# A change to a kernel

A Trainium2 kernel in raw Bass. Each change is traced through the code before it is run; then its result is given, and at the end why.

## The inputs

From the reference program:

~~~python
D_MODEL = 1024
BATCH = 1
SEQ = 1024
DEPTH = 1
D_MIX = D_MODEL
D_A = D_MIX // 2
D_B = D_MIX - D_A
CHUNK = 128
H_A = 4
HD_A = D_A // H_A
H_B = 4
HD_B = D_B // H_B
CONV_W = 31
D_FF = 4 * D_MODEL
IN_COLS = 2 * D_A + 2 * D_B
EPS = 1e-6
DEPTH_2 = 2
N_A_LAYERS = DEPTH_2 // 2
N_B_LAYERS = DEPTH_2 - N_A_LAYERS
QB = 128
DA_HEAD_DIM = 64
DA_HEADS = D_MODEL // (2 * DA_HEAD_DIM)
DA_QK = DA_HEADS * 2 * DA_HEAD_DIM
DA_V = DA_HEADS * 2 * DA_HEAD_DIM
DA_IN = 2 * DA_QK + DA_V + DA_V
LAMBDA_INIT = tuple(0.8 - 0.6 * math.exp(-0.3 * l) for l in range(N_A_LAYERS))
SB_HEAD_DIM = 64
SB_HEADS = D_MODEL // SB_HEAD_DIM
SB_W = SB_HEADS * SB_HEAD_DIM
SB_IN = SB_W + SB_W
ROPE_THETA = 500000.0
ROT_DIM = DA_HEAD_DIM // 4
RMS_EPS = 1e-6
_drawn_inputs = setup_inputs
def setup_inputs(seed=0):
    out = dict(first_inputs(seed))
    for name, value in second_inputs(seed + 1).items():
        if name != "x":
            out[name + "_2"] = value
    return out
def setup_inputs(seed=0):
    import zlib
    import numpy as np
    out = dict(_drawn_inputs(seed))
    spreads = {}
    factors = {'sgu_ln_g': 3.856,
     'sgu_ln_b': 8.0,
     'conv_ln_b': 4.939,
     'a_norm_2': 4.021,
     'a_q_norm_2': 8.0,
     'a_k_norm_2': 8.0,
     'a_lq1_2': 7.542,
     'a_lk1_2': 5.4,
     'a_lk2_2': 4.772,
     'a_subln_2': 6.245,
     'kv_norm_2': 7.005,
     'b_norm_2': 7.102}
    for name, (base, spread) in spreads.items():
        noise = np.random.default_rng([zlib.crc32(name.encode()), seed]).standard_normal(out[name].shape)
        drawn = base * np.exp(spread * noise) if base else spread * noise
        out[name] = __import__('jax').numpy.asarray(drawn.astype(out[name].dtype))
    for name, factor in factors.items():
        out[name] = (out[name] * factor).astype(out[name].dtype)
    return out
~~~

## The kernel

This version passes the check below. Parts that the changes do not touch are left out, as marked.

~~~python
import math
from contextlib import ExitStack
import concourse.bass as bass
from concourse import mybir
F32 = mybir.dt.float32
F16 = mybir.dt.float16
BF16 = mybir.dt.bfloat16
I32 = mybir.dt.int32
ALU = mybir.AluOpType
ACT = mybir.ActivationFunctionType
AX = mybir.AxisListType
P = 128
S = 1024
D = 1024
NT = S // P
EPS = 1e-6
# ... lines 17 to 31 left out
    def up(self, *key, by=1):
        self.n += by
        self.value[key] = self.n
        return self.sem, by
    def at(self, *key):
        return self.sem, self.value.get(key, 1)
    def last(self):
        return self.sem, self.n
class Nothing:
    def then_inc(self, sem, by):
        return self
# ... lines 43 to 45 left out
    def wait_ge(self, sem, value):
        if sem and self.passed.get(sem.name, 0) < value:
            self.passed[sem.name] = value
            if self.engine:
                self.engine.wait_ge(sem, value)
    def matmul(self, *a, **k):
        return self.engine.matmul(*a, **k) if self.engine else Nothing()
    def transpose(self, *a):
        return self.engine.transpose(*a) if self.engine else Nothing()
    def dma_start(self, *a):
        return self.engine.dma_start(*a) if self.engine else Nothing()
    def activation(self, *a, **k):
        return self.engine.activation(*a, **k) if self.engine else Nothing()
    def copy(self, *a):
        return self.engine.copy(*a) if self.engine else Nothing()
    def memset(self, *a):
        return self.engine.memset(*a) if self.engine else Nothing()
    def tensor_copy(self, *a):
        return self.engine.tensor_copy(*a) if self.engine else Nothing()
    def tensor_tensor(self, *a):
        return self.engine.tensor_tensor(*a) if self.engine else Nothing()
    def tensor_scalar(self, *a):
        return self.engine.tensor_scalar(*a) if self.engine else Nothing()
    def scalar_tensor_tensor(self, out, in0, scalar, in1, op0, op1):
        if not self.engine:
            return Nothing()
        return self.engine.scalar_tensor_tensor(out=out, in0=in0, scalar=scalar, in1=in1, op0=op0, op1=op1)
# ... lines 73 to 76 left out
    def tensor_reduce(self, *a, **k):
        return self.engine.tensor_reduce(*a, **k) if self.engine else Nothing()
    def reciprocal(self, *a):
        return self.engine.reciprocal(*a) if self.engine else Nothing()
# ... lines 81 to 89 left out
        self.turn, self.place, self.held, self.before, self.emptied = 0, {}, {}, {}, {}
    def again(self):
        self.turn, self.held = 0, {}
    def take(self, key, among=range(8)):
        i = among[self.turn % len(among)]
        self.turn += 1
        return self.take_at(key, i)
    def take_at(self, key, i):
        self.place[key], self.before[key] = i, self.held.get(i)
        self.held[i] = key
        return self.aps[i]
    def ap(self, key):
        return self.aps[self.place.get(key, 0)]
    def empty(self, keys, signal, *mark):
        up = signal.up(*mark)
        for key in keys:
            self.emptied[key] = signal.last()
        return up
    def free(self, key):
        return self.emptied.get(self.before[key], (None, 0))
# ... lines 110 to 130 left out
def block_kernel(nc, A):
    ctx = ExitStack()
    with ctx:
        def sb(name, shape, dt=F32):
            return ctx.enter_context(nc.sbuf_tensor(name, shape, dt))
        signals = {}
        def sig(name):
            if name not in signals:
                signals[name] = Signal(ctx.enter_context(nc.semaphore("s_" + name)))
            return signals[name]
        R0 = sb("R0", [P, 8192])
        R1 = sb("R1", [P, 8192])
        R2 = sb("R2", [P, 8192])
        R3 = sb("R3", [P, 4096 + 4 * (S + PAD)])
        RG = sb("RG", [P, 16384])
        WS = RG[:, 8192:16384]
        ident = sb("ident", [P, P])
        ones = sb("ones", [P, P])
        OV = sb("OV", [P, 2304])
# ... lines 150 to 155 left out
        sqb = OV[:, 1024:1536]
# ... lines 157 to 159 left out
        identb = sb("identb", [P, P], BF16)
        maskb = sb("maskb", [P, P], BF16)
        cols = sb("cols", [P, 60])
        PB = sb("PB", [P, 256])
        qg, kg, subln = PB[:, 0:64], PB[:, 64:128], PB[:, 128:256]
        lamt = sb("lamt", [P, 8])
# ... lines 166 to 173 stand in the diff
        orr = sb("orr", [P, 16])
        epst = sb("epst", [P, 1])
        PS = ctx.enter_context(nc.psum_tensor("PS", [P, 4096], F32))
        banks = Banks(PS)
# ... lines 178 to 184 stand in the diff
        def w_col(i, j):
            return col(72 + 3 * (i % 4) + j)
        def w_inv(i):
            return col(48 + i % 3)
        def w_scale(i, j=0):
            return col(51 + 2 * (i % 3) + j)
# ... lines 191 to 207 left out
        def view_kt(R):
            return R[:, 0:8192].rearrange("p (k n) -> p k n", k=8)
        def tokens4(a):
            return a.rearrange("p (t q) -> p t q", t=4)
        HT = R0[:, :].bitcast(F16).rearrange("p (t s k q) -> p t s k q", t=8, s=2, k=8)
# ... lines 213 to 224 left out
        def cols512(n):
            return slice(512 * n, 512 * n + 512)
# ... lines 227 to 239 left out
        V = R3[:, 0:4096].rearrange("p (t d) -> p t d", t=8)
# ... lines 241 to 248 left out
        FH = [R3[:, 4096 * i:4096 * i + 4096].bitcast(F16).rearrange("p (s k n) -> p s k n", s=2, k=4)
              for i in range(2)]
        pairs = cols[:, 0:16].rearrange("p (k o) -> p k o", k=8)
# ... lines 252 to 263 stand in the diff
        V2 = R2[:, :].bitcast(F16).rearrange("p (s t d) -> p s t d", s=2, t=8)
        Q2 = R3[:, 0:8192].bitcast(F16).rearrange("p (s k n) -> p s k n", s=2, k=8)
        EB = [WS[:, 1024 * i:1024 * i + 1024] for i in range(3)]
        EC = [WS[:, 3072 + 1025 * i:3072 + 1025 * i + 1025] for i in range(4)]
# ... lines 268 to 270 left out
        XB3 = view_kt(R1)
        OUT = [R3[:, 1024 * i:1024 * i + 1024] for i in range(8)]
        half_first = [(mi, n) for n in range(2) for mi in range(4)]
# ... lines 274 to 280 stand in the diff
        def down_order(c, n):
# ... lines 282 to 284 left out
        def tensor(e):
            full = sig("bank_full")
            def product_t(i, m, n, rhs, key):
                b = banks.take(key)
                e.wait_ge(*sig("weight").at(i))
                e.wait_ge(*banks.free(key))
                last = 3 if w_wide(i) else 7
                for k in range(last + 1):
                    for ws, hs in ((0, 0), (0, 1), (1, 0)):
                        mm = e.matmul(b, w_half(i, ws)[:, k, 128 * m:128 * m + 128], rhs(k, n, hs),
                                      start=(k == 0 and ws + hs == 0), stop=(k == last and ws == 1))
                mm.then_inc(*full.up(*key))
                last_product[i] = key
            def product_n(i, t, key):
# ... lines 299 to 301 left out
                for k in range(8):
                    for hs, ws in ((0, 0), (0, 1), (1, 0)):
                        mm = e.matmul(b, h_lhs(k, t, hs), w_half(i, ws)[:, k, :],
# ... lines 305 to 310 left out
            def sums(name, n, sq):
# ... lines 312 to 314 left out
                for t in range(4):
                    for k in range(2):
                        mm = e.matmul(b[:, t:t + 1], sq[:, k, 128 * t:128 * t + 128], ones[:, 0:1],
# ... lines 318 to 456 left out
            def qk_turn(u):
# ... lines 458 to 460 left out
                for h in range(4):
                    mm = e.transpose(b[:, 128 * h:128 * h + 128], qkb[:, u % 2, 128 * h:128 * h + 128], ident[:, :])
# ... lines 463 to 482 left out
            def turn(name, i, u, src16):
                both = i < 4
                if both:
                    b = [banks.take_at((name, u, 0), 4 + u % 2).bitcast(F16)]
                    b = [b[0][:, 0:512], b[0][:, 512:1024]]
                    e.wait_ge(*banks.free((name, u, 0)))
                else:
                    b = [banks.take_at((name, u, s), 4 + s).bitcast(F16) for s in range(2)]
                    e.wait_ge(*banks.free((name, u, 0)))
                    e.wait_ge(*banks.free((name, u, 1)))
                for s in range(2):
# ... lines 494 to 555 stand in the diff
                        spread("kv_norm_2", 0)
                    e.wait_ge(*sig("bank_dve").at("ot", 4 * n + 3, 1))
# ... lines 558 to 580 left out
            def gate_turn(i, among):
                for g in range(2):
# ... lines 583 to 585 left out
                    for k in range(4):
                        at = 512 * g + 128 * k
                        mm = e.transpose(b[:, 128 * k:128 * k + 128], GG[:, i, at:at + 128], ident[:, :])
# ... lines 589 to 639 left out
        def vector(e):
# ... lines 641 to 645 left out
            def power(inv, f, top, bits=14):
                e.tensor_scalar(inv, top, TINY, 2.0 ** -bits, ALU.max, ALU.mult).then_inc(*step.up())
                e.wait_ge(*step.last())
                e.tensor_scalar(inv.bitcast(I32), inv.bitcast(I32), EXPONENT, None,
                                ALU.bitwise_and).then_inc(*step.up())
                e.wait_ge(*step.last())
                return e.reciprocal(f, inv)
            def low_half(high, low, src, f):
                return e.scalar_tensor_tensor(low, src, f, high, ALU.mult, ALU.subtract)
# ... lines 655 to 667 left out
                e.tensor_tensor(w_scale(i, j), w_inv(i), inv, ALU.mult).then_inc(*sig("w_scale").up(i, j))
            def h_scale(i, norm):
                at = NORM[norm]
                scale(i, HINV[:, at:at + 1])
# ... lines 672 to 717 left out
            def bank_low(key, dst):
                e.wait_ge(*sig("bank_high").at(*key))
                e.scalar_tensor_tensor(dst, banks.ap(key), 2.0 ** -20, bank_high(key), ALU.mult,
                                       ALU.subtract).then_inc(*banks.empty([key], sig("bank_dve"), *key))
# ... lines 722 to 764 left out
            e.tensor_tensor_reduce(LB0[:, 256:320], LB0[:, 256:320], LB0[:, 320:384], 1.0, 0.0, ALU.mult, ALU.add,
                                   lamt[:, 1:2]).then_inc(*sig("lambda_sums").up())
            e.wait_ge(*sig("lambda_exp").at())
            e.tensor_scalar(lamt[:, 4:5], lamt[:, 3:4], -LAM0, None, ALU.add).then_inc(*step.up())
# ... lines 769 to 784 stand in the diff
                power(col(6 + j), col(118 + j), col(116 + j), 10).then_inc(*step.up())
                e.wait_ge(*step.last())
                e.tensor_scalar(g, g, col(118 + j), None, ALU.mult).then_inc(*sig("qk_gains").up(j))
            e.tensor_tensor(ssc, scl[:, 6:7], scl[:, 7:8], ALU.mult).then_inc(*sig("constants").up("ssc"))
# ... lines 789 to 796 left out
            def conv_first(m):
                e.wait_ge(*sig("glu").at(m, 1))
                e.tensor_scalar(MIX[:, 4 + m, :], G[:, m, 0:S], tap(0, m), gain("conv_b", m), ALU.mult,
                                ALU.add).then_inc(*sig("conv_dve").up(m, 0))
# ... lines 801 to 1023 left out
            def qk_low(u):
                key = ("qt", u)
                e.wait_ge(*sig("qk_high").at(u))
                e.tensor_tensor(qk_dst(u, 1), banks.ap(key).rearrange("p (h q) -> p h q", h=4), qk_dst(u, 0),
                                ALU.subtract).then_inc(*banks.empty([key], sig("bank_dve"), *key))
# ... lines 1029 to 1038 left out
            for c in range(2):
                for t in range(NT):
# ... lines 1041 to 1052 stand in the diff
                    h_scale(29, "a_norm_2")
            measure(30)
            convert(30)
            def turned_pair(name, i, u, dst16, out):
                b = banks.ap((name, u, 0)).bitcast(F16).rearrange("p (s j q) -> p s j q", s=2, j=4)[:, :, 0:i + 1, :]
                e.wait_ge(*full.at(name, u, 1))
                e.tensor_copy(dst16[:, :, 0:i + 1, :], b).then_inc(*banks.empty([(name, u, 0)], out, u))
            def turned_half(name, i, u, s, dst16, out):
                b = banks.ap((name, u, s)).bitcast(F16).rearrange("p (j q) -> p j q", j=8)[:, 0:i + 1, :]
                e.wait_ge(*full.at(name, u, s))
                e.tensor_copy(dst16[:, s, 0:i + 1, :], b).then_inc(*banks.empty([(name, u, s)], out, *((u,) if s else (u, 0))))
            def finish_tile(i):
# ... lines 1065 to 1068 left out
                e.tensor_tensor(o3, o3, r3, ALU.mult).then_inc(*step.up())
                e.wait_ge(*sig("gg_gain").at(i))
# ... lines 1071 to 1076 stand in the diff
                e.wait_ge(*(sig("o_gated_pool").at(i) if i < 4 or i == 7 else sig("o_gated_dve").at(i)))
                e.tensor_reduce(col(18 + i % 4), OO[:, 1024 * i:1024 * i + 1024], AX.X, ALU.max,
                                apply_absolute_value=True).then_inc(*step.up())
            def finish_end(bt4):
                e.wait_ge(*step.last())
# ... lines 1082 to 1143 stand in the diff
            for i in (4, 5, 6):
                finish_tile(i)
            for i in (7, 4, 5, 6):
                finish_top(i)
            finish_end(1)
# ... lines 1149 to 1155 stand in the diff
                        diagonal(("final_g", 1), ("kv_norm_2", 0), 0)
                        normalize("kv_norm_2", 0, X3, lambda k: SQ2[:, k, :])
# ... lines 1158 to 1261 left out
            for t in range(NT):
# ... lines 1263 to 1265 left out
                for c in range(2):
                    cc = col(96 + 2 * t + c)
                    e.wait_ge(*sig("weight").at(40 + c))
                    e.tensor_tensor(cc, w_inv(40 + c), col(63 + t), ALU.mult).then_inc(*sig("out_scale").up(t, c))
                    o = OUT[t][:, cols512(c)]
                    e.wait_ge(*full.at("xr", t, c))
                    e.wait_ge(*sig("bank_act").at("fo", t, c))
                    e.tensor_tensor(o, banks.ap(("xr", t, c)), o, ALU.add).then_inc(
                        *banks.empty([("xr", t, c)], sig("bank_dve"), "xr", t, c))
        def scalar(e):
            full = sig("bank_full")
            def convert(i):
                e.wait_ge(*sig("w_factor").at(i))
                j = {40: 39, 41: 37, 31: 28}.get(i, i - 3)
                if j >= 0:
# ... lines 1281 to 1288 stand in the diff
            def feed(i, use):
                if (i, use) in CONVERT:
                    convert(CONVERT[i, use])
            def squares(name, n, X, sq, *ready):
                for r in ready:
                    e.wait_ge(*r)
                e.activation(sq[:, 0:4, :], X[:, 0:4, cols512(n)], ACT.Square).then_inc(*sig("squares_act").up(name, n))
                e.wait_ge(*full.at("sums", name, n))
                e.wait_ge(*sig("constants").at("eps"))
                e.activation(st[:, 4 * n:4 * n + 4], banks.ap(("sums", name, n))[:, 0:4], ACT.Sqrt, bias=epst[:, 0:1],
                             scale=1.0 / D).then_inc(*banks.empty([("sums", name, n)], sig("root"), name, n))
# ... lines 1300 to 1305 left out
            def bank_high_act(key):
                e.wait_ge(*full.at(*key))
                e.activation(bank_high(key), banks.ap(key), ACT.Copy, scale=2.0 ** -20).then_inc(
                    *sig("bank_high").up(*key))
# ... lines 1310 to 1517 left out
            def spill():
                e.wait_ge(*sig("final_x").at(0, 7))
                e.wait_ge(*sig("final_x").at(1, 7))
                e.dma_start(xs, R1[:, :]).then_inc(*sig("spilled").up(by=16))
# ... lines 1522 to 1531 left out
            for c in range(2):
                for t in range(NT):
                    feed(26 + c, t + 1)
# ... lines 1535 to 1541 stand in the diff
                for c in range(2):
                    key = ("gg", t, c)
                    e.wait_ge(*full.at("gg", t, 1))
# ... lines 1545 to 1622 stand in the diff
                        normalize("kv_norm_2", 0, lambda k: SQ2[:, k, :], full.at("ao", 1, 3, 0))
                    feed(30 + c, 4 * n + mi + 1)
            for c in range(2):
                for z, (mi, n) in enumerate(half_first if c == 0 else tile_first):
# ... lines 1627 to 1714 left out
        def gpsimd(e):
# ... lines 1716 to 1775 left out
            def up(c):
                for z in range(8):
                    if c == 0 and z == 3:
                        normalize("norm2", 1, lambda k: SQ2n[:, k, :])
                    feed(UP[c], z + 1)
                e.wait_ge(*sig("ff_peak").at(c))
                across(col(121 + c % 2), col(112 + c % 2)).then_inc(*sig("ff_top").up(c))
# ... lines 1783 to 1821 left out
            for t in range(NT):
# ... lines 1823 to 1825 left out
                e.wait_ge(*sig("bank_act").at("gg", t, 1))
                e.tensor_tensor(gg, gg, subln.rearrange("p (o e) -> p o e", o=1).broadcast_to([P, 8, P]),
                                ALU.mult).then_inc(*sig("gg_gain").up(t))
            def finish_tile(i):
# ... lines 1830 to 1833 left out
                e.wait_ge(*sig("o_out").at(i, 1))
# ... lines 1835 to 1837 left out
                e.tensor_tensor(o, o, GG[:, i, :], ALU.mult).then_inc(*sig("o_gated_pool").up(i))
# ... lines 1839 to 1856 stand in the diff
            for n in range(2):
                for j, (c, mi) in enumerate([(c, mi) for c in range(2) for mi in range(4)]):
# ... lines 1859 to 1876 left out
            N = len(sb_units)
# ... lines 1878 to 1889 left out
        def sync(e):
# ... lines 1891 to 1896 left out
            for i in range(4):
                if i == 2:
                    load(0)
                e.dma_start(X0[:, 2 * i:2 * i + 2, :],
                            A["x"][0].rearrange("(t p) d -> p t d", p=P)[:, 2 * i:2 * i + 2, :]).then_inc(
# ... lines 1902 to 1908 stand in the diff
                load(i)
            e.wait_ge(*sig("bank_full").at("zb", 127))
# ... lines 1911 to 1916 left out
            for t in range(NT):
                for c in range(2):
                    e.wait_ge(*sig("bank_dve").at("xr", t, c))
                    e.dma_start(od[:, t, cols512(c)], OUT[t][:, cols512(c)]).then_inc(*sig("out").up(by=16))
# ... lines 1921 to 1928 stand in the diff
        def qk_dst(u, s):
            which, c, t = qk_units[u]
            return QT[:, t, s, 4 * c:4 * c + 4, :] if which == 0 else KTt[:, s, 4 * c:4 * c + 4, 128 * t:128 * t + 128]
# ... lines 1932 to 1938 left out
        def _(e):
            sync(Program(e))
        @block.scalar
        def _(e):
            scalar(Program(e))
        @block.vector
        def _(e):
            vector(Program(e))
        @block.gpsimd
        def _(e):
            gpsimd(Program(e))
        @block.tensor
        def _(e):
# ... lines 1952 to 1960 left out
    row, col = i[:, None], i[None, :]
# ... lines 1962 to 1989 left out
~~~

## The check

Each version is built for the chip and then run in the instruction-level simulator with its race detector on. The run must end, and the outputs must be finite and agree with the reference within bounds. A version can fail by a data race, a semaphore race, a deadlock, NaN or inf, wrong values, a read of memory that it has not written, or a refusal by the build. The simulator fills memory that was never written with NaN and refuses most reads of bytes that still belong to an earlier tile.

## Change 1, to the kernel above

~~~diff
--- before.py
+++ after.py
@@ -166,8 +166,8 @@
         st = sb("st", [P, 64])
         rs = sb("rs", [P, 64])
         dg = sb("dg", [P, 4, P])
-        mx = sb("mx", [P, 8])
-        ls = sb("ls", [P, 8])
+        mx = sb("mx", [P, 32])
+        ls = OV[:, 1792:1920]
         oss2 = sb("oss2", [P, 64])
         scl = sb("scl", [P, 128])
         oss = sb("oss", [P, 16])
@@ -178,7 +178,7 @@
         xs = nc.dram_tensor("xspill", [P, 8192], F32, kind="Internal").ap()
         xs2 = nc.dram_tensor("xspill2", [P, 8192], F32, kind="Internal").ap()
         HINV = scl[:, 0:6]
-        ssc, osc, wsc, ainv = scl[:, 14:15], scl[:, 15:17], lamt[:, 6:8], scl[:, 17:18]
+        ssc = scl[:, 14:15]
         ksc, zsc, nsc, vsc = (scl[:, 6 + 2 * i:8 + 2 * i] for i in range(4))
         def col(i, n=1):
             return scl[:, i:i + n]
@@ -252,12 +252,11 @@
         SQF = [SQ2n, SQ1]
         QT = R2[:, :].bitcast(F16).rearrange("p (t s k q) -> p t s k q", t=8, s=2, k=8)
         KTt = R3[:, 0:8192].bitcast(F16).rearrange("p (s k n) -> p s k n", s=2, k=8)
-        VV = R1[:, :].bitcast(F16).rearrange("p (s t d) -> p s t d", s=2, t=8)
+        VV = view_kt(R1)
         GG = R0[:, :].rearrange("p (t d) -> p t d", t=8)
-        EA = [WS[:, 1024 * i:1024 * i + 1024] for i in range(3)]
-        E2 = [WS[:, 3072 + 1024 * i:4096 + 1024 * i] for i in range(4)]
-        AD = [a.bitcast(F16).rearrange("p (s n) -> p s n", s=2) for a in E2]
-        AT = [a.bitcast(F16).rearrange("p (s j q) -> p s j q", s=2, j=8) for a in (OV[:, 0:1024], WS[:, 7168:8192])]
+        EA = [WS[:, 1024 * i:1024 * i + 1024] for i in range(4)]
+        E2 = [WS[:, 4096 + 1024 * i:5120 + 1024 * i] for i in range(3)]
+        AT = [OV[:, 0:1024], WS[:, 7168:8192]]
         OO = R2
         X3 = view_kt(R3)
         K2 = R1[:, :].bitcast(F16).rearrange("p (s k n) -> p s k n", s=2, k=8)
@@ -274,7 +273,25 @@
         tile_first = [(mi, n) for mi in range(4) for n in range(2)]
         q_units = [(c, t) for c in range(2) for t in range(4)] + [(c, t) for c in range(2) for t in range(4, 8)]
         qk_units = [(0, c, t) for c, t in q_units] + [(1, c, t) for c in range(2) for t in range(NT)]
-        da_units = [(i, h) for i in range(NT) for h in range(8)]
+        da_groups = [(i, range(h, h + n)) for i in range(NT) for n in [(4, 2, 1, 1, 1, 1, 1, 1)[i]]
+                     for h in range(0, 8, n)]
+        da_first = sum(i < 4 for i, _ in da_groups)
+        def da_bank(u, c):
+            if u < da_first:
+                return 2 * (u % 3) + c
+            return 2 * ((da_first + 2 * (u - da_first) + c) % 3)
+        def da_width(u):
+            i, hs = da_groups[u]
+            return len(hs) * 128 * (i + 1)
+        def da_scores(u, c):
+            b = da_bank(u, c)
+            return PS[:, 512 * b:512 * b + da_width(u)]
+        def da_scale(u, c, x=0):
+            return 8 * (u % 4) + c * len(da_groups[u][1]) + x
+        def halves(n):
+            return [(s, 512 * s, min(512, n - 512 * s)) for s in range((n + 511) // 512)]
+        def l_sum(c, i, h, n=1):
+            return ls[:, 64 * c + 8 * i + h:64 * c + 8 * i + h + n]
         sb_units = [(i, h) for i in range(NT) for h in range(16)]
         def width(i):
             return 128 * (i + 1)
@@ -494,62 +511,75 @@
                     for j in range(i + 1):
                         mm = e.transpose(b[s][:, 128 * j:128 * j + 128], src16[:, s, 128 * j:128 * j + 128], identh)
                     mm.then_inc(*full.up(name, u, s))
-            def finish_turn(bt4, among):
-                for t in range(4):
-                    i = 4 * bt4 + t
-                    for g in range(2):
-                        b = banks.take(("ot", i, g), among)
-                        e.wait_ge(*sig("o_gated_pool").at(i) if bt4 == 0 or t == 3 else sig("o_gated_dve").at(i))
-                        e.wait_ge(*banks.free(("ot", i, g)))
-                        for k in range(4):
-                            at = 1024 * i + 512 * g + 128 * k
-                            mm = e.transpose(b[:, 128 * k:128 * k + 128], OO[:, at:at + 128], ident[:, :])
-                        mm.then_inc(*full.up("ot", i, g))
+            def finish_turn(i, g, bank):
+                b = banks.take_at(("ot", i, g), bank)
+                e.wait_ge(*sig("o_gated_pool").at(i) if i < 4 or i == 7 else sig("o_gated_dve").at(i))
+                e.wait_ge(*banks.free(("ot", i, g)))
+                for k in range(4):
+                    at = 1024 * i + 512 * g + 128 * k
+                    mm = e.transpose(b[:, 128 * k:128 * k + 128], OO[:, at:at + 128], ident[:, :])
+                mm.then_inc(*full.up("ot", i, g))
             e.wait_ge(*sig("constants").at("mask_q"))
             e.wait_ge(*sig("constants").at("identh"))
             e.wait_ge(*sig("bank_dve").at("qt", 31))
-            N = len(da_units)
-            for u in range(N + 4):
+            def scores(u):
+                i, hs = da_groups[u]
+                w = width(i)
+                for c in range(2):
+                    for q in range(0, da_width(u), 512):
+                        banks.take_at(("za", u, c, q), da_bank(u, c) + q // 512)
+                        e.wait_ge(*banks.free(("za", u, c, q)))
+                for x, h in enumerate(hs):
+                    z = [da_scores(u, c)[:, w * x:w * x + w] for c in range(2)]
+                    for q in range(0, w, 512):
+                        n = min(512, w - q)
+                        for a, b in ((0, 0), (0, 1), (1, 0)):
+                            for c in range(2):
+                                pr = slice(64 * c, 64 * c + 64)
+                                e.matmul(z[c][:, q:q + n], QT[pr, i, a, h, :], KTt[pr, b, h, q:q + n],
+                                         start=(a + b == 0), stop=(a == 1))
+                    mm = [e.matmul(z[c][:, w - 128:w], identb[:, :], maskb[:, :], start=False, stop=True,
+                                   skip_group_check=True) for c in range(2)]
+                for c in range(2):
+                    mm[c].then_inc(*full.up("za", u, c))
+            def turn_a(v, part):
+                if 0 <= v < N and part < len(halves(da_width(v))):
+                    s, at, n = halves(da_width(v))[part]
+                    b = banks.take_at(("ta", v, s), 6)
+                    e.wait_ge(*sig("joined_a").at(v))
+                    e.wait_ge(*banks.free(("ta", v, s)))
+                    for x in range(0, n, 128):
+                        mm = e.transpose(b[:, x:x + 128], EA[v % 4][:, at + x:at + x + 128], ident[:, :])
+                    mm.then_inc(*full.up("ta", v, s))
+            N = len(da_groups)
+            for u in range(N + 3):
+                turn_a(u - 2, 0)
                 if u < N:
-                    i, h = da_units[u]
-                    w = width(i)
-                    for c in range(2):
-                        pr = slice(64 * c, 64 * c + 64)
-                        for q in range(0, w, 512):
-                            n = min(512, w - q)
-                            z = banks.take_at(("za", u, c, q), 2 * c + q // 512)
-                            e.wait_ge(*banks.free(("za", u, c, q)))
-                            for a, b in ((0, 0), (0, 1), (1, 0)):
-                                e.matmul(z[:, 0:n], QT[pr, i, a, h, :], KTt[pr, b, h, q:q + n],
-                                         start=(a + b == 0), stop=(a == 1))
-                        e.matmul(z[:, n - 128:n], identb[:, :], maskb[:, :], start=False, stop=True,
-                                 skip_group_check=True).then_inc(*full.up("za", u, c))
-                if u >= 4:
-                    i, h = da_units[u - 4]
-                    g, at = h // 4, AT[(u - 4) % 2]
-                    if h % 4 == 0:
-                        bo = banks.take_at(("pva", i, g), 6 + g)
-                        e.wait_ge(*banks.free(("pva", i, g)))
-                        e.wait_ge(*sig("bank_dve").at("vv", 1, NT - 1))
-                    bo = banks.ap(("pva", i, g))
-                    e.wait_ge(*sig("turned_a_act").at(u - 4) if i < 4 and u % 2 == 0 else sig("turned_a_dve").at(u - 4))
-                    if i >= 4:
-                        e.wait_ge(*sig("turned_a_act").at(u - 4))
-                    for j in range(i + 1):
-                        for a, b in ((0, 0), (0, 1), (1, 0)):
-                            mm = e.matmul(bo[:, 128 * (h % 4):128 * (h % 4) + 128], at[:, a, j, :],
-                                          VV[:, b, j, 128 * h:128 * h + 128],
-                                          start=(j + a + b == 0), stop=(j == i and a == 1))
-                    mm.then_inc(*full.up("pva", i, h))
-                if 3 <= u < N + 3:
-                    e.wait_ge(*sig("split_a").at(u - 3))
-                    turn("ta", da_units[u - 3][0], u - 3, AD[(u - 3) % 4])
-                if u == 51:
-                    finish_turn(0, (4, 5))
+                    scores(u)
+                turn_a(u - 2, 1)
+                if u >= 3:
+                    v = u - 3
+                    i, hs = da_groups[v]
+                    for x, h in enumerate(hs):
+                        if h % 4 == 0:
+                            banks.take_at(("pva", i, h // 4), 7)
+                            e.wait_ge(*banks.free(("pva", i, h // 4)))
+                            e.wait_ge(*sig("bank_act").at("vv", 1, NT - 1))
+                        bo = banks.ap(("pva", i, h // 4))
+                        for j in range(i + 1):
+                            at = width(i) * x + 128 * j
+                            e.wait_ge(*sig("turned_a").at(v, at // 512))
+                            mm = e.matmul(bo[:, 128 * (h % 4):128 * (h % 4) + 128], AT[v % 2][:, at:at + 128],
+                                          VV[:, j, 128 * h:128 * h + 128], start=(j == 0), stop=(j == i))
+                    mm.then_inc(*full.up("pva", i, hs[-1]))
+                for x in {N: range(4), N + 1: range(4, 8)}.get(u, ()):
+                    finish_turn(x // 2, x % 2, x % 6)
             for n in range(2):
                 for j, (c, mi) in enumerate([(c, mi) for c in range(2) for mi in range(4)]):
                     if n == 0 and j == 4:
-                        finish_turn(1, range(8))
+                        for i in range(4, 8):
+                            finish_turn(i, 0, 2 * i - 8)
+                            finish_turn(i, 1, 2 * i - 7)
                     if n == 1 and j == 2:
                         sums("kv_norm_2", 0, SQ2)
                     if n == 1 and j == 4:
@@ -769,16 +799,6 @@
             e.wait_ge(*step.last())
             e.tensor_tensor(lamt[:, 5:6], lamt[:, 4:5], lamt[:, 2:3], ALU.subtract).then_inc(*step.up())
             e.wait_ge(*step.last())
-            e.tensor_scalar(wsc[:, 0:1], lamt[:, 5:6], -1.0, None, ALU.mult).then_inc(*step.up())
-            e.wait_ge(*step.last())
-            e.tensor_tensor(wsc[:, 1:2], lamt[:, 5:6], wsc[:, 0:1], ALU.max).then_inc(*step.up())
-            e.wait_ge(*step.last())
-            e.tensor_scalar(wsc[:, 1:2], wsc[:, 1:2], 1.0, None, ALU.add).then_inc(*step.up())
-            e.wait_ge(*step.last())
-            power(ainv, col(120), wsc[:, 1:2]).then_inc(*step.up())
-            e.wait_ge(*step.last())
-            e.tensor_tensor(wsc[:, 1:2], col(120), lamt[:, 5:6], ALU.mult)
-            e.tensor_copy(wsc[:, 0:1], col(120)).then_inc(*step.up())
             for g, j in ((qg, 0), (kg, 1)):
                 e.tensor_reduce(col(116 + j), g, AX.X, ALU.max, apply_absolute_value=True).then_inc(*step.up())
                 e.wait_ge(*step.last())
@@ -1041,12 +1061,8 @@
                     feed(26 + c, t + 1)
                     if (c, t) == (0, 0):
                         qk_low(31)
-                    bank_low(("vv", c, t), VV[:, 1, t, cols512(c)])
                     if t == 0:
-                        e.tensor_scalar(osc[:, c:c + 1], w_inv(26 + c), HINV[:, 3:4], 2.0 ** 20, ALU.mult,
-                                        ALU.mult).then_inc(*step.up())
-                        e.wait_ge(*step.last())
-                        e.tensor_tensor(osc[:, c:c + 1], osc[:, c:c + 1], ainv, ALU.mult).then_inc(*sig("osc").up(c))
+                        h_scale(26 + c, "a_norm_2")
             for t in range(NT):
                 if t == 0:
                     h_scale(28, "a_norm_2")
@@ -1071,6 +1087,12 @@
                 e.wait_ge(*step.last())
                 e.tensor_tensor(o, o, GG[:, i, :], ALU.mult).then_inc(*sig("o_gated_dve").up(i))
             def finish_start(bt4):
+                l1, m = l_sum(0, 4 * bt4, 0, 32), oss2[:, 32 * bt4:32 * bt4 + 32]
+                e.wait_ge(*sig("exp").at(da_first - 1 if bt4 == 0 else len(da_groups) - 1, 1))
+                e.tensor_tensor(l1, l1, l1, ALU.mult).then_inc(*step.up())
+                e.wait_ge(*step.last())
+                e.wait_ge(*sig("o_sum").at(4 * bt4 + 3, 1))
+                e.scalar_tensor_tensor(m, l1, EPS * P, m, ALU.mult, ALU.add).then_inc(*sig("o_mean").up(bt4))
                 e.wait_ge(*sig("o_root").at(bt4))
                 e.reciprocal(rs[:, 32:64], st[:, 32:64]).then_inc(*sig("o_rs").up(bt4))
             def finish_top(i):
@@ -1082,62 +1104,67 @@
                 e.tensor_reduce(col(123), col(18, 4), AX.X, ALU.max).then_inc(*sig("o_peak").up(bt4))
                 e.wait_ge(*sig("o_top").at(bt4))
                 power(col(61 + bt4), col(125 + bt4), col(124)).then_inc(*sig("o_factor").up(bt4))
-            def finish_low(bt4):
-                for i in range(4 * bt4, 4 * bt4 + 4):
-                    for g in range(2):
-                        key = ("ot", i, g)
-                        e.wait_ge(*sig("o_high").at(i, g))
-                        low_half(HT[:, i, 0, 4 * g:4 * g + 4, :], HT[:, i, 1, 4 * g:4 * g + 4, :],
-                                 banks.ap(key).rearrange("p (k q) -> p k q", k=4), col(125 + bt4)).then_inc(
-                            *banks.empty([key], sig("bank_dve"), *key))
-            N = len(da_units)
+            def finish_low(i, g):
+                key = ("ot", i, g)
+                e.wait_ge(*sig("o_high").at(i, g))
+                low_half(HT[:, i, 0, 4 * g:4 * g + 4, :], HT[:, i, 1, 4 * g:4 * g + 4, :],
+                         banks.ap(key).rearrange("p (k q) -> p k q", k=4), col(125 + i // 4)).then_inc(
+                    *banks.empty([key], sig("bank_dve"), *key))
+            def top(u, sides):
+                n, w = len(da_groups[u][1]), width(da_groups[u][0])
+                c, m = sides[0], da_scale(u, sides[0])
+                if len(sides) == 2:
+                    b = 512 * da_bank(u, 0)
+                    z = PS[:, b:b + 1024].rearrange("p (c k) -> p c k", c=2)[:, :, 0:n * w]
+                    z = z.rearrange("p c (h k) -> p c h k", h=n)
+                    m = mx[:, m:m + 2 * n]
+                    out = m.rearrange("p (c h) -> p c h", c=2)
+                else:
+                    z, m = da_scores(u, c), mx[:, m:m + 1]
+                    out = m
+                e.wait_ge(*full.at("za", u, sides[-1]))
+                e.tensor_reduce(out, z, AX.X, ALU.max, negate=True).then_inc(*step.up())
+                e.wait_ge(*step.last())
+                e.tensor_scalar(m, m, ssc, None, ALU.mult).then_inc(*sig("top_a").up(u, sides[-1]))
+            N = len(da_groups)
             e.wait_ge(*sig("constants").at("ssc"))
             for u in range(N + 4):
-                if u < N:
-                    w = width(da_units[u][0])
-                    for c in range(2):
-                        j = 2 * (u % 4) + c
-                        z = PS[:, 1024 * c:1024 * c + 1024]
-                        e.wait_ge(*full.at("za", u, c))
-                        e.tensor_reduce(mx[:, j:j + 1], z[:, 0:w], AX.X, ALU.max, negate=True).then_inc(*step.up())
-                        e.wait_ge(*step.last())
-                        e.tensor_tensor(mx[:, j:j + 1], mx[:, j:j + 1], ssc, ALU.mult).then_inc(*sig("top_a").up(u, c))
+                if u < da_first:
+                    top(u, (0, 1))
+                elif u < N:
+                    top(u, (0,))
+                    top(u, (1,))
                 if 1 <= u < N + 1:
                     v = u - 1
-                    w, j = width(da_units[v][0]), 2 * (v % 4)
-                    a, a2 = EA[v % 3], E2[v % 4]
+                    i, hs = da_groups[v]
+                    w, n = width(i), len(hs)
+                    a, a2 = EA[v % 4], E2[v % 3]
+                    ri, ro = oss[:, 8 * (v % 2):8 * (v % 2) + n], oss[:, 8 * (v % 2) + 4:8 * (v % 2) + 4 + n]
                     e.wait_ge(*sig("exp").at(v, 1))
-                    e.reciprocal(oss[:, j:j + 2], ls[:, j:j + 2]).then_inc(*step.up())
+                    e.reciprocal(ri, l_sum(1, i, hs[0], n)).then_inc(*step.up())
                     e.wait_ge(*step.last())
-                    e.tensor_tensor(oss[:, j:j + 2], oss[:, j:j + 2], wsc, ALU.mult).then_inc(*step.up())
+                    e.scalar_tensor_tensor(ro, l_sum(0, i, hs[0], n), lamt[:, 5:6], ri, ALU.mult,
+                                           ALU.mult).then_inc(*step.up())
                     e.wait_ge(*step.last())
-                    e.tensor_scalar(a2[:, 0:w], a2[:, 0:w], oss[:, j + 1:j + 2], None, ALU.mult).then_inc(*step.up())
-                    e.wait_ge(*step.last())
-                    e.scalar_tensor_tensor(a[:, 0:w], a[:, 0:w], oss[:, j:j + 1], a2[:, 0:w], ALU.mult,
-                                           ALU.add).then_inc(*sig("joined_a").up(v))
-                if u >= 4 and da_units[u - 4][1] % 4 == 3:
-                    i, h = da_units[u - 4]
-                    c0 = 8 * i + 4 * (h // 4)
-                    e.wait_ge(*sig("o_square").at(i, h // 4))
+                    for x in range(n):
+                        ax = a[:, w * x:w * x + w]
+                        join = e.scalar_tensor_tensor(ax, a2[:, w * x:w * x + w], ro[:, x:x + 1], ax, ALU.mult, ALU.add)
+                    join.then_inc(*sig("joined_a").up(v))
+                if u >= 4 and da_groups[u - 4][1][-1] % 4 == 3:
+                    i, hs = da_groups[u - 4]
+                    g = hs[-1] // 4
+                    c0 = 8 * i + 4 * g
+                    e.wait_ge(*sig("o_square").at(i, g))
                     e.tensor_reduce(oss2[:, c0:c0 + 4], sqb.rearrange("p (h e) -> p h e", h=4), AX.X,
-                                    ALU.add).then_inc(*sig("o_sum").up(i, h // 4))
-                if 3 <= u < N + 3:
-                    v = u - 3
-                    i = da_units[v][0]
-                    if v >= 2:
-                        e.wait_ge(*full.at("pva", *da_units[v - 2]))
-                    if i >= 4:
-                        turned_half("ta", i, v, 1, AT[v % 2], sig("turned_a_dve"))
-                    elif v % 2:
-                        turned_pair("ta", i, v, AT[v % 2], sig("turned_a_dve"))
-                if u == 37:
+                                    ALU.add).then_inc(*sig("o_sum").up(i, g))
+                if u == da_first + 5:
                     finish_start(0)
-                if 40 <= u < 48 and u % 2 == 0:
-                    finish_top((u - 40) // 2)
-                if u == 48:
+                if u in (da_first + 8, da_first + 10, da_first + 12, da_first + 13):
+                    finish_top({8: 0, 10: 1, 12: 2, 13: 3}[u - da_first])
+                if u == da_first + 15:
                     finish_end(0)
-                if u == 51:
-                    finish_low(0)
+                for x in {N: range(4), N + 1: range(4, 8)}.get(u, ()):
+                    finish_low(x // 2, x % 2)
             measure(31)
             convert(31)
             finish_start(1)
@@ -1149,7 +1176,9 @@
             for n in range(2):
                 for j, (c, mi) in enumerate([(c, mi) for c in range(2) for mi in range(4)]):
                     if n == 0 and j == 4:
-                        finish_low(1)
+                        for i in range(4, 8):
+                            finish_low(i, 0)
+                            finish_low(i, 1)
                     if n == 1 and j == 2:
                         squares("kv_norm_2", 0, X3, SQ2, full.at("ot", 7, 1), sig("bank_dve").at("ao", 1, 3, 0))
                     if n == 1 and j == 4:
@@ -1281,8 +1310,7 @@
                     e.wait_ge(*full.at(*last_product.get(j, ())))
                 if i == 31:
                     e.wait_ge(*full.at("pva", NT - 1, 7))
-                    e.wait_ge(*sig("joined_a").at(63))
-                    e.wait_ge(*sig("split_a").at(63))
+                    e.wait_ge(*sig("joined_a").at(len(da_groups) - 1))
                 if i == 41:
                     e.wait_ge(*full.at("pvb", NT - 1, 15))
                 e.activation(w_slot(i)[:, 0:4096], w_raw(i), ACT.Copy, scale=w_col(i, 2)).then_inc(*sig("w_high").up(i))
@@ -1535,7 +1563,10 @@
                     if (c, t) == (0, 0):
                         qk_high(31)
                     e.wait_ge(*sig("spilled").at())
-                    bank_high_act(("vv", c, t))
+                    e.wait_ge(*full.at("vv", c, t))
+                    e.wait_ge(*sig("w_scale").at(26 + c, 0))
+                    e.activation(VV[:, t, cols512(c)], banks.ap(("vv", c, t)), ACT.Copy, scale=w_scale(26 + c)).then_inc(
+                        *banks.empty([("vv", c, t)], sig("bank_act"), "vv", c, t))
             for t in range(NT):
                 if t == NT - 1:
                     convert(30)
@@ -1545,78 +1576,71 @@
                     e.wait_ge(*sig("w_scale").at(28 + c, 0))
                     e.activation(GG[:, t, cols512(c)], banks.ap(key), ACT.Silu, scale=w_scale(28 + c)).then_inc(
                         *banks.empty([key], sig("bank_act"), *key))
-            def finish_high(bt4):
-                e.wait_ge(*sig("o_factor").at(bt4))
-                for i in range(4 * bt4, 4 * bt4 + 4):
-                    for g in range(2):
-                        key = ("ot", i, g)
-                        e.wait_ge(*full.at(*key))
-                        e.activation(HT[:, i, 0, 4 * g:4 * g + 4, :], banks.ap(key).rearrange("p (k q) -> p k q", k=4),
-                                     ACT.Copy, scale=col(125 + bt4)).then_inc(*sig("o_high").up(i, g))
+            def finish_high(i, g):
+                key = ("ot", i, g)
+                e.wait_ge(*sig("o_factor").at(i // 4))
+                e.wait_ge(*full.at(*key))
+                e.activation(HT[:, i, 0, 4 * g:4 * g + 4, :], banks.ap(key).rearrange("p (k q) -> p k q", k=4),
+                             ACT.Copy, scale=col(125 + i // 4)).then_inc(*sig("o_high").up(i, g))
             def finish_root(bt4):
-                e.wait_ge(*sig("o_sum").at(4 * bt4 + 3, 1))
+                e.wait_ge(*sig("o_mean").at(bt4))
                 if bt4:
                     e.wait_ge(*sig("o_rs").at(0))
-                e.activation(st[:, 32:64], oss2[:, 32 * bt4:32 * bt4 + 32], ACT.Sqrt, bias=epst[:, 0:1],
-                             scale=1.0 / P).then_inc(*sig("o_root").up(bt4))
-            N = len(da_units)
+                e.activation(st[:, 32:64], oss2[:, 32 * bt4:32 * bt4 + 32], ACT.Sqrt, scale=1.0 / P).then_inc(*sig("o_root").up(bt4))
+            def turned(v, part):
+                if 0 <= v < N and part < len(halves(da_width(v))):
+                    s, at, n = halves(da_width(v))[part]
+                    e.wait_ge(*full.at("ta", v, s))
+                    if v >= 2:
+                        i, hs = da_groups[v - 2]
+                        e.wait_ge(*full.at("pva", i, hs[-1]))
+                    e.copy(AT[v % 2][:, at:at + n], banks.ap(("ta", v, s))[:, 0:n]).then_inc(
+                        *banks.empty([("ta", v, s)], sig("turned_a"), v, s))
+            def exp(u, c):
+                i, hs = da_groups[u]
+                w = width(i)
+                out = EA[u % 4] if c == 0 else E2[u % 3]
+                e.wait_ge(*sig("top_a").at(u, c) if u >= da_first else sig("top_a").at(u, 1))
+                if c == 0 and u >= 4:
+                    e.wait_ge(*full.at("ta", u - 4, halves(da_width(u - 4))[-1][0]))
+                if c == 1 and u >= 3:
+                    e.wait_ge(*sig("joined_a").at(u - 3))
+                held = [("za", u, c, q) for q in range(0, da_width(u), 512)]
+                for x, h in enumerate(hs):
+                    j = da_scale(u, c, x)
+                    ex = e.activation(out[:, w * x:w * x + w], da_scores(u, c)[:, w * x:w * x + w], ACT.Exp,
+                                      bias=mx[:, j:j + 1], scale=ssc, accum_out=l_sum(c, i, h))
+                ex.then_inc(*banks.empty(held, sig("exp"), u, c))
+            N = len(da_groups)
             for u in range(N + 4):
                 if u < N:
-                    w = width(da_units[u][0])
-                    for c in range(2):
-                        j = 2 * (u % 4) + c
-                        z = PS[:, 1024 * c:1024 * c + 1024]
-                        out = EA[u % 3] if c == 0 else E2[u % 4]
-                        e.wait_ge(*sig("top_a").at(u, c))
-                        if c == 0 and u >= 3:
-                            e.wait_ge(*sig("split_a").at(u - 3))
-                        if c == 1 and u >= 4:
-                            e.wait_ge(*full.at("ta", u - 4, 1))
-                        held = [("za", u, c, q) for q in range(0, w, 512)]
-                        e.activation(out[:, 0:w], z[:, 0:w], ACT.Exp, bias=mx[:, j:j + 1], scale=ssc,
-                                     accum_out=ls[:, j:j + 1]).then_inc(*banks.empty(held, sig("exp"), u, c))
-                if 2 <= u < N + 2:
-                    v = u - 2
-                    w = width(da_units[v][0])
-                    e.wait_ge(*sig("joined_a").at(v))
-                    e.copy(AD[v % 4][:, 0, 0:w], EA[v % 3][:, 0:w]).then_inc(*sig("high_a").up(v))
-                if u >= 4 and da_units[u - 4][1] % 4 == 3:
-                    i, h = da_units[u - 4]
-                    g = h // 4
+                    exp(u, 0)
+                if u >= 4 and da_groups[u - 4][1][-1] % 4 == 3:
+                    i, hs = da_groups[u - 4]
+                    g = hs[-1] // 4
                     bo = banks.ap(("pva", i, g))
-                    e.wait_ge(*full.at("pva", i, h))
-                    e.wait_ge(*sig("osc").at(g))
+                    e.wait_ge(*full.at("pva", i, hs[-1]))
                     if (i, g) != (0, 0):
                         e.wait_ge(*(sig("o_sum").at(i, 0) if g else sig("o_sum").at(i - 1, 1)))
-                    e.activation(sqb, bo, ACT.Square, scale=osc[:, g:g + 1]).then_inc(*sig("o_square").up(i, g))
-                    e.activation(OO[:, 1024 * i + 512 * g:1024 * i + 512 * g + 512], bo, ACT.Copy,
-                                 scale=osc[:, g:g + 1]).then_inc(*banks.empty([("pva", i, g)], sig("o_out"), i, g))
-                if 3 <= u < N + 3:
-                    v = u - 3
-                    i = da_units[v][0]
-                    if i >= 4 or v % 2 == 0:
-                        if v >= 2:
-                            e.wait_ge(*full.at("pva", *da_units[v - 2]))
-                        if i >= 4:
-                            b = banks.ap(("ta", v, 0)).bitcast(F16).rearrange("p (j q) -> p j q", j=8)[:, 0:i + 1, :]
-                            e.wait_ge(*full.at("ta", v, 0))
-                            e.copy(AT[v % 2][:, 0, 0:i + 1, :], b).then_inc(
-                                *banks.empty([("ta", v, 0)], sig("turned_a_act"), v))
-                        else:
-                            b = banks.ap(("ta", v, 0)).bitcast(F16).rearrange("p (s j q) -> p s j q", s=2, j=4)
-                            e.wait_ge(*full.at("ta", v, 1))
-                            e.copy(AT[v % 2][:, :, 0:i + 1, :], b[:, :, 0:i + 1, :]).then_inc(
-                                *banks.empty([("ta", v, 0)], sig("turned_a_act"), v))
-                if u == 37:
+                    e.activation(sqb, bo, ACT.Square).then_inc(*sig("o_square").up(i, g))
+                    e.copy(OO[:, 1024 * i + 512 * g:1024 * i + 512 * g + 512], bo).then_inc(
+                        *banks.empty([("pva", i, g)], sig("o_out"), i, g))
+                turned(u - 2, 1)
+                if u < N:
+                    exp(u, 1)
+                turned(u - 1, 0)
+                if u == da_first + 5:
                     finish_root(0)
-                if u == 51:
-                    finish_high(0)
+                for x in {N: range(4), N + 1: range(4, 8)}.get(u, ()):
+                    finish_high(x // 2, x % 2)
             convert(31)
             finish_root(1)
             for n in range(2):
                 for j, (c, mi) in enumerate([(c, mi) for c in range(2) for mi in range(4)]):
                     if n == 0 and j == 4:
-                        finish_high(1)
+                        for i in range(4, 8):
+                            finish_high(i, 0)
+                            finish_high(i, 1)
                     if n == 1 and j == 2:
                         squares("kv_norm_2", 0, X3, SQ2, full.at("ot", 7, 1), sig("bank_dve").at("ao", 1, 3, 0))
                     if n == 1 and j == 4:
@@ -1839,18 +1863,9 @@
             def finish_peak(bt4):
                 e.wait_ge(*sig("o_peak").at(bt4))
                 across(col(124), col(123)).then_inc(*sig("o_top").up(bt4))
-            N = len(da_units)
-            for u in range(N + 4):
-                if 2 <= u < N + 2:
-                    v = u - 2
-                    w = width(da_units[v][0])
-                    e.wait_ge(*sig("high_a").at(v))
-                    e.tensor_tensor(AD[v % 4][:, 1, 0:w], EA[v % 3][:, 0:w], AD[v % 4][:, 0, 0:w],
-                                    ALU.subtract).then_inc(*sig("split_a").up(v))
-                if 38 <= u < 46 and u % 2 == 0:
-                    finish_tile((u - 38) // 2)
-                if u == 48:
-                    finish_peak(0)
+            for i in range(4):
+                finish_tile(i)
+            finish_peak(0)
             measure(31)
             finish_tile(7)
             finish_peak(1)
@@ -1902,7 +1917,7 @@
                     *sig(f"x_in{i}").up(by=16))
             for i in range(1, 32):
                 load(i)
-            e.wait_ge(*sig("bank_full").at("za", 63, 1))
+            e.wait_ge(*sig("bank_full").at("za", len(da_groups) - 1, 1))
             e.wait_ge(*sig("spilled").at())
             e.dma_start(R3[:, 0:8192], xs).then_inc(*sig("x_back").up(by=16))
             for i in range(32, 42):
@@ -1921,8 +1936,6 @@
             e.wait_ge(*sig("out").last())
         def bank_high(key):
             name, c, *at = key
-            if name == "vv":
-                return VV[:, 0, at[0], cols512(c)]
             if name == "v2":
                 return V2[:, 0, at[0], cols512(c)]
             return (K2 if name == "k2" else Q2)[:, 0, 4 * c + at[0], cols512(at[1])]
~~~

### Trace

**Step 1. Hunks in order.**
- Buffers: `mx` grows to 32 columns, `ls` moves to `OV[:, 1792:1920]`, and `osc`, `wsc`, `ainv` go.
- `VV` becomes fp32 over R1. `EA` has 4 slots, `E2` 3, `AT` is fp32, and `AD` goes.
- `da_groups` replaces `da_units`, with new bank and scale indices.
- PE: `scores`, `turn_a` (bank 6), PV (bank 7), per-half `finish_turn`.
- DVE: no weight normalization; `h_scale(26 + c)`; `o_mean`; `finish_low` per half; `top`; a new join.
- ACT: `convert(31)` waits, `VV` evacuation, `exp`, `turned`, `finish_high`, `finish_root`.
- Pool: the split is removed and the tiles run straight. Sync waits on the last group. `bank_high` loses `vv`.

**Step 2. Counts.** Row tile 0 gives 2 groups, tile 1 gives 4, tiles 2 to 7 give 8 each: N = 54 and `da_first` = 2+4+8+8 = 22. Widths are 512, 512, 384, 512, then 640 to 1024. The largest `da_scale` is 8·3+4+3 = 31, inside 32. `l_sum` tops out at 64+56+7 = 127, inside 128. `oss` uses at most 8+4+4 = 16. All fit.

**Step 3. Space.** In bytes per partition, leaving out PAD and unseen lines: R0–R2 98304, R3 32768, RG 65536, OV 9216, `ident` and `ones` 1024, `identb` and `maskb` 512, `cols` 240, PB 1024, `lamt` 32, `st` and `rs` 512, `dg` 2048, `mx` 128, `oss2` 256, `scl` 512, `oss` and `orr` 128, `epst` 4. The sum is 212244 against about 212,800, before 16·PAD. With a 31-tap convolution, PAD near 30 adds 480, giving 212724. The net growth is +96 − 32 = 64 bytes. It fits on that reading; the hidden lines cannot be totalled.

**Step 4. Does `ls` share OV with something live?** `AT[0]` is 0:1024 and `sqb` 1024:1536, both disjoint from 1792:1920. The other OV views are left out, so this cannot be closed. The first write is `exp(0,0)`, behind `top_a`, behind PE's wait on `bank_dve` for `("qt", 31)`, so the query/key phase is over by then.

**Step 5. Score banks.** For u < 22 the pair is 2·(u%3)+c. u=19 holds 2,3; u=20 holds 4,5; u=21 holds 0,1. From u=22 each side has two banks: (22,0) takes 2,3; (22,1) 4,5; (23,0) 0,1; (23,1) 2,3. `take_at` and `held` both step q by 512, so keys match, and each wait falls on an exp already reachable: from u=23, (u,1) waits on `exp(u-1,0)`, (u,0) on `exp(u-2,1)`. Banks 6 and 7 stay outside the rotation.

**Step 6. Accumulation bits.** Several heads share one bank for tiles 0 and 1. A `start` clears the whole bank's bits on the quadrants its output touches, as the Trainium skill's PSUM page says. Each head's three products and its mask product finish before the next head's `start`, so nothing open is cleared. Sides c=0 and c=1 interleave in different banks. The mask uses `start=False` on the last 128 columns of the last chunk, whose bits are set. PV in bank 7 also finishes each head before the next one starts.

**Step 7. `top`.** With two sides the input is [P,2,n,w] and the output [P,2,n]; column c·n+h agrees with `da_scale`. It waits for side 1, and matmuls complete in order, so side 0 is done. Rewriting an `mx` slot at u follows DVE's wait on `exp(u-4,1)` at trip u-3.

**Step 8. SBUF slots.** `exp(u,0)` waits for the last transpose of u-4 before refilling `EA[u%4]`. `exp(u,1)` waits `joined_a(u-3)` before `E2[u%3]`. `turned(v)` waits for PV of v-2 before `AT[v%2]`. Joins and exps of several heads signal on the last one only; both engines are strict FIFO in the skill. The WS extents, 4096+3072+1024, are disjoint.

**Step 9. Can the loop lock up?** ACT trip u: `exp(u,0)`, evacuate u-4, `turned(u-2,1)`, `exp(u,1)`, `turned(u-1,0)`. The last needs PE trip u+1's first transpose, which needs `joined_a(u-1)` from DVE trip u and bank 6 freed by `turned(u-2,1)`, issued earlier. PE trip u's PV at a new half waits for the evacuation in ACT trip u, which needs scores already issued and `o_sum` from an earlier DVE trip. At u=27 DVE posts `o_mean`, ACT answers `o_root`, and DVE had already posted `joined_a(26)`. No cycle.

**Step 10. The tail.** PE u=54 turns halves 0–3 into banks 0–3, freed by `exp(53)`. u=55 uses 4, 5, 0, 1; banks 0 and 1 need `finish_low(0,·)` from DVE trip 54. ACT reaches `finish_high` after `turned(53,0)`, which PE trip 55 issues first, after `joined_a(53)` that DVE posts before its `finish_low`. It drains. PV of 53 runs at PE 56, evacuation at ACT 57.

**Step 11. OO over QT, both in R2.** OO half (i,0) overwrites the high half of QT tile i. For i=4 it is evacuated at the trip where head 7 is scored, now before `exp(u,1)`. Could side 1 still be reading QT? Both sides' QT products precede `mm[0]`, the mask of side 0, and `exp(u,0)` waits on that through `top_a(u,0)`. In-order matmul completion closes it.

**Step 12. VV and `w_scale`.** ACT waits `w_scale(26 + c, 0)`, written by DVE at t=0. Columns: 26→55, 27→51, 28→53, 29→55. DVE no longer waits on ACT per tile in this loop, so could `h_scale(29)` overwrite column 55 early? ACT's `convert(29)` waits for the last product of 26. If it is fed under use 27, it follows every c=0 evacuation on ACT, and DVE's low part would follow `w_high`. The `CONVERT` table and DVE's convert are left out, so this stays a possible hazard. PE's wait moved to `bank_act`, with the writer.

**Step 13. Arithmetic.** The join gives e1 + e2·l1·lam5/l2, which is l1 times the true row. Its squares carry l1², and `o_mean` adds EPS·P·l1², so the root is l1·sqrt(ms+eps), and l1 cancels in the gain. `VV` holds true units, so dropping `osc` is consistent. l1 is squared in place at u=27, after its last read at u=22. The operands are legal: ACT and DVE read PSUM, Pool touches only SBUF.

**Step 14. Removed waits.** `split_a` guarded `AD` and Pool's reads of `EA`, both now gone; `convert(31)` keeps PV and `joined_a(53)`. `rs` is rewritten after `finish_top(3)` saw Pool's tile 3. HT over GG waits on the gated tiles through `o_factor`.

**Step 15. Weighing.** No printed line leads to a certain fault. The doubts left are unseen OV neighbours of `ls` and the column 55 reuse. The riskiest new access is the OO write over QT before `exp(u,1)`, closed by `mm[c].then_inc(*full.up("za", u, c))` coming after all QT products. The forecast is a pass.

Verdict before the run: it passes the check (chance of passing: 77 in 100).

### Result

The version passed the check. It also gave the right result on a Trainium2 chip.

## Why change 1 passed

A near version deadlocked:

~~~text
DeadlockException: Deadlock detected!
simulate(): machine quiescent with 32 timeline(s) still parked — deadlock:
  core 0 I-119: parked on SemWait { wait: SyncWait { sync_type: semaphore, id: 100, ant_name: Some("s_bank_full"), wait_mode: sem_ge_imm, wait_value: Some(644), wait_reg: None }, receive_overhead_ns: 0 }
  core 0 I-1386: parked on SemWait { wait: SyncWait { sync_type: semaphore, id: 100, ant_name: Some("s_bank_full"), wait_mode: sem_ge_imm, wait_value: Some(565), wait_reg: None }, receive_overhead_ns: 8 }
[cut]
~~~

From that version to this one:

~~~diff
--- before.py
+++ after.py
@@ -512,6 +512,6 @@
                         mm = e.transpose(b[s][:, 128 * j:128 * j + 128], src16[:, s, 128 * j:128 * j + 128], identh)
                     mm.then_inc(*full.up(name, u, s))
-            def finish_turn(i, g, among):
-                b = banks.take(("ot", i, g), among)
+            def finish_turn(i, g, bank):
+                b = banks.take_at(("ot", i, g), bank)
                 e.wait_ge(*sig("o_gated_pool").at(i) if i < 4 or i == 7 else sig("o_gated_dve").at(i))
                 e.wait_ge(*banks.free(("ot", i, g)))
@@ -573,13 +573,12 @@
                                           VV[:, j, 128 * h:128 * h + 128], start=(j == 0), stop=(j == i))
                     mm.then_inc(*full.up("pva", i, hs[-1]))
-                if da_first + 16 <= u < da_first + 24:
-                    x = u - da_first - 16
-                    finish_turn(x // 2, x % 2, (6,))
+                for x in {N: range(4), N + 1: range(4, 8)}.get(u, ()):
+                    finish_turn(x // 2, x % 2, x % 6)
             for n in range(2):
                 for j, (c, mi) in enumerate([(c, mi) for c in range(2) for mi in range(4)]):
                     if n == 0 and j == 4:
                         for i in range(4, 8):
-                            finish_turn(i, 0, range(8))
-                            finish_turn(i, 1, range(8))
+                            finish_turn(i, 0, 2 * i - 8)
+                            finish_turn(i, 1, 2 * i - 7)
                     if n == 1 and j == 2:
                         sums("kv_norm_2", 0, SQ2)
@@ -1165,6 +1164,5 @@
                 if u == da_first + 15:
                     finish_end(0)
-                if da_first + 17 <= u < da_first + 25:
-                    x = u - da_first - 17
+                for x in {N: range(4), N + 1: range(4, 8)}.get(u, ()):
                     finish_low(x // 2, x % 2)
             measure(31)
@@ -1634,6 +1632,5 @@
                 if u == da_first + 5:
                     finish_root(0)
-                if da_first + 17 <= u < da_first + 25:
-                    x = u - da_first - 17
+                for x in {N: range(4), N + 1: range(4, 8)}.get(u, ()):
                     finish_high(x // 2, x % 2)
             convert(31)
~~~

The change could most easily have broken where the finished halves are turned for `HT`. Here that runs at `for x in {N: range(4), N + 1: range(4, 8)}.get(u, ())`, with `finish_turn(x // 2, x % 2, x % 6)`. No `scores` remain by then, and banks 0 to 5 are only waiting for `exp` of the last groups and, for x = 6 and 7, `finish_low` of x = 0 and 1.

The near version ran them at `da_first + 16 <= u`, in bank `(6,)`, which `turn_a` also uses. At u = 38 PE puts half 0 in bank 6. At u = 39 `turn_a(37, 0)` waits for bank 6, which `finish_low` frees only at the end of DVE's trip 39. That trip begins with `top(39, (0,))`, whose scores PE issues after `turn_a(37, 0)`. ACT's `turned(37, 0)` is stuck too: a cycle.

The message names no operations, but both printed waits are on `s_bank_full`. Counting increments from `turn_a(37, 0)` to `("za", 53, 1)` gives 79, as 644 − 565 does. So 565 is likely ACT's wait for that transpose, and 644 the sync queue's wait for the last scores. The deciding rule comes from the code: each engine's queue is in order, so a bank's release must not lie behind work that depends on what the engine waiting for that bank issues only later.

The trace in hindsight. The forecast was right. Step 10 decided it, with step 9: it places the turns in banks 0 to 5 after the last scores and shows that each wait is reachable. Step 2 overstates one number: groups of four heads occur only at u = 0 and 1, so the largest `da_scale` is 8·3+2+1 = 27, at u = 3, and 31 is only a bound; the fit in 32 columns holds. Steps 3, 4 and 12 rested partly on left-out lines: PAD, the other OV views, and the `CONVERT` table. The pass settles them for the simulator: the build found space, and no race or bad value came from `ls` in OV or from reuse of column 55. The chip gave the right result too, though that alone does not show that no race exists. The trace named no certain second fault.

To carry over. When transposes or evacuations are moved into a software-pipelined loop, check for each PSUM bank they share that the release does not sit on another engine behind work that the waiting engine issues only later.
